# A change to a kernel

A Trainium2 kernel in Tile. Each change is traced through the code before it is run; then its result is given, and at the end why.

## The inputs

From the reference program:

~~~python
D_MODEL = 1024
BATCH = 1
SEQ = 512
DEPTH = 1
DEC_BATCH = 1
DEC_SEQ = 2048
PAST_LEN = 128
HEAD_DIM = 64
N_Q_HEADS = 8
N_KV_HEADS = 2
GQA_GROUP = N_Q_HEADS // N_KV_HEADS
D_ATTN = N_Q_HEADS * HEAD_DIM
D_KV = N_KV_HEADS * HEAD_DIM
WINDOW = 128
BLOCK = 128
POOL_WINDOWS = (2, 4, 8, 16)
N_POOL_GROUPS = len(POOL_WINDOWS)
D_POOL = 256
POOL_GROUP_DIM = D_POOL // N_POOL_GROUPS
D_HYENA = 256
HYENA_ORDER = 2
FILTER_BANDS = 16
FILTER_EMB = 1 + 2 * FILTER_BANDS
FILTER_HIDDEN = 64
N_FILTERS = 2 * HYENA_ORDER
DECAY_FAST_PCT = 0.3
DECAY_SLOW_PCT = 1.5
DECAY_TARGET = 1e-2
SHORT_CONV = 3
D_IN_PROJ = D_ATTN + 2 * D_KV + D_POOL + (HYENA_ORDER + 1) * D_HYENA
D_CAT = D_ATTN + D_POOL + D_HYENA
D_FF = 2816
FFN_CONV = 3
EPS = 1e-6
NEG_INF = -1e30
kernel_name = "hymba_style_bidir_hybrid_encoder"
~~~

The reference program's inputs, by name, type and shape:

~~~text
x_prompt: float32 [1, 512, 1024]
x_sample: float32 [1, 2048, 1024]
norm1_g: float32 [1, 1024]
w_in: float32 [1, 1024, 1792]
q_norm_g: float32 [1, 64]
k_norm_g: float32 [1, 64]
attn_sink: float32 [1, 8]
pool_w: float32 [1, 4, 64, 64]
pool_scale: float32 [1, 256]
hy_conv_w: float32 [1, 3, 768]
hy_conv_b: float32 [1, 768]
filt_w1: float32 [1, 33, 64]
filt_b1: float32 [1, 64]
filt_freq1: float32 [1, 64]
filt_w2: float32 [1, 64, 64]
filt_b2: float32 [1, 64]
filt_freq2: float32 [1, 64]
filt_w3: float32 [1, 64, 1024]
hy_bias: float32 [1, 2, 256]
out_norm_g: float32 [1, 1024]
w_out: float32 [1, 1024, 1024]
norm2_g: float32 [1, 1024]
w_ffn_in: float32 [1, 1024, 5632]
ffn_conv_w: float32 [1, 3, 5632]
ffn_conv_b: float32 [1, 5632]
w_ffn_out: float32 [1, 2816, 1024]
~~~

## The kernel

This version passes the check below. Parts that the changes do not touch are left out, as marked.

~~~python
from contextlib import ExitStack
import itertools
import math
import numpy as np
import concourse.bass as bass
import concourse.tile as tile
from concourse import mybir
from concourse._compat import with_exitstack
F32 = mybir.dt.float32
F32R = mybir.dt.float32r
AF = mybir.ActivationFunctionType
ALU = mybir.AluOpType
PSUM = bass.MemoryType.PSUM
DRAM = bass.MemoryType.DRAM
DM = 1024
KD = DM // 128
# ... lines 17 to 29 left out
        self.L = L
# ... lines 31 to 41 left out
def _shape_tables():
    t = {}
    f8 = np.float64
    k1 = np.arange(32, dtype=f8)
# ... lines 46 to 55 left out
    for nm, qs in (("s1a", (0, 2)), ("s1b", (1, 3))):
# ... lines 57 to 71 left out
    for nm, qs in (("i1a", (0, 2)), ("i1b", (1, 3))):
# ... lines 73 to 79 left out
    bias = np.where(dist[:, None, :] <= 128, -slopes[None, :, None] * dist[:, None, :], -1e30)
# ... lines 81 to 92 left out
        L, N2, J, R, G, Cp = s.L, s.N2, s.J, s.R, s.G, s.Cp
# ... lines 94 to 163 left out
TABLES = ["bias"] + [a + b for b in ("_s", "_p") for a in ("t2f", "t2i", "fix", "zt", "dec")]
DIRECT = ["x_prompt", "x_sample", "norm1_g", "w_in", "w_out", "norm2_g", "w_ffn_in", "w_ffn_out"]
def _arrays(inputs):
# ... lines 167 to 170 left out
    p = {k: t[k] for k, _ in CONST + MCONST if k in t}
# ... lines 172 to 190 left out
    out = {k: x[k] for k in DIRECT}
    for nm, lay in (("cst", CONST), ("mcst", MCONST)):
        out[nm] = np.ascontiguousarray(np.concatenate([p[k].reshape(128, n) for k, n in lay], 1))
# ... lines 194 to 200 stand in the diff
        self.ctx, self.tc, self.nc, self.d = ctx, tc, tc.nc, d
        self.dr = ctx.enter_context(tc.tile_pool(name="dr", bufs=1, space=DRAM))
        self.qkv, self.pT, self.kd, self.cat, self.x2, self.act = {}, {}, {}, {}, {}, {}
        for s in SEQS.values():
            n = s.name
            self.qkv[n] = self.dr.tile([s.L, 768], F32, name="qkv" + n)
            self.pT[n] = self.dr.tile([DM, s.L], F32, name="pT" + n)
            self.kd[n] = self.dr.tile([2, 128, 32, s.Cp], F32, name="kd" + n)
            self.cat[n] = self.dr.tile([DM, s.L], F32, name="cat" + n)
            self.x2[n] = self.dr.tile([s.L, DM], F32, name="x2" + n)
            self.act[n] = self.dr.tile([D_FF, s.L], F32, name="act" + n)
    def consts(self, c):
        nc, d = self.nc, self.d
        t = c.tile([128, sum(n for _, n in CONST)], F32, name="cst")
# ... lines 215 to 227 left out
    def mixer_consts(self, c):
        nc, d = self.nc, self.d
        t = c.tile([128, sum(n for _, n in MCONST)], F32, name="mcst")
# ... lines 231 to 242 left out
    def bank(self, i):
        return self.ps.tile([128, 512], F32, tag=f"b{i}", name=f"b{i}")
    def rotate(self, ids):
        it = itertools.cycle(ids)
        return lambda: self.bank(next(it))
# ... lines 248 to 253 stand in the diff
        nc.vector.tensor_tensor(lo, x, hi, op=ALU.subtract)
    def mm3(self, ps, lhi, llo, rhi, rlo, start, stop):
        nc = self.nc
        nc.tensor.matmul(ps, lhsT=lhi, rhs=rhi, start=start, stop=False)
        nc.tensor.matmul(ps, lhsT=lhi, rhs=rlo, start=False, stop=False)
        nc.tensor.matmul(ps, lhsT=llo, rhs=rhi, start=False, stop=stop)
    def row(self, pool, src, name):
# ... lines 261 to 277 stand in the diff
                k = k0 + i
                nc.tensor.transpose(ps[:, i * 128:i * 128 + n], xn[:n, 128 * k:128 * k + 128], self.ident[:n, :n])
            pv = ps.rearrange("p (k t) -> p k t", k=4)[:, :, :n]
            h = hi[:, k0:k0 + 4, c0:c0 + n]
            nc.scalar.activation(h, pv, AF.Copy)
            nc.vector.tensor_tensor(lo[:, k0:k0 + 4, c0:c0 + n], pv, h.bitcast(F32), op=ALU.subtract)
    def proj(self, g):
        nc, tc, d = self.nc, self.tc, self.d
        steps = [(m, [("p", 0)]) for m in (0, 1, 2, 4, 5, 6, 3)]
        starts = {0: 0, 1: 3, 2: 7, 3: 10}
        for st in range(17):
            steps.append((st % 7, [("s", c) for c in starts if starts[c] <= st < starts[c] + 7]))
        left = {}
        for _, us in steps:
            for u in us:
                left[u] = left.get(u, 0) + 1
        seen = {u: set() for u in left}
        order = list(left)
        with tc.tile_pool(name="proj", bufs=2) as pool:
            g1 = self.row(pool, d["norm1_g"][0], "g1")
            h = {}
            def prep(u):
                n, c = u
                hi = pool.tile([128, KD, 512], F32R, tag="hhi", name="hhi")
                lo = pool.tile([128, KD, 512], F32R, tag="hlo", name="hlo")
# ... lines 303 to 310 stand in the diff
                wv = d["w_in"][0, :, m * 256:m * 256 + 256].rearrange("(k p) f -> p k f", p=128)
                for k in range(0, KD, 2):
                    w = pool.tile([128, 2, 256], F32, tag="w", bufs=2, name="w")
                    nc.sync.dma_start(out=w, in_=wv[:, k:k + 2])
                    self.split(w, whi[:, k:k + 2], wlo[:, k:k + 2])
                return whi, wlo
            def unit(u, m, whi, wlo):
                n, c = u
                hi, lo = h[u]
                if m < 3:
                    for t in range(0, 4, 2):
                        o = pool.tile([128, 512], F32, tag="o", bufs=2, name="o")
                        for i in range(2):
                            ts = slice((t + i) * 128, (t + i) * 128 + 128)
                            ps = g()
                            for k in range(KD):
                                self.mm3(ps[:, :256], hi[:, k, ts], lo[:, k, ts], whi[:, k], wlo[:, k], k == 0, k == KD - 1)
                            nc.scalar.activation(o[:, i * 256:i * 256 + 256], ps[:, :256], AF.Copy)
                            yield 2600
                        r0 = c * 512 + t * 128
                        nc.sync.dma_start(
                            out=self.qkv[n][r0:r0 + 256, m * 256:m * 256 + 256].rearrange("(t p) f -> p t f", p=128),
                            in_=o.rearrange("p (t f) -> p t f", t=2))
                else:
                    for hh in range(2):
                        o = pool.tile([128, 512], F32, tag="o", bufs=2, name="o")
                        ps = g()
                        for k in range(KD):
                            fs = slice(hh * 128, hh * 128 + 128)
                            self.mm3(ps, whi[:, k, fs], wlo[:, k, fs], hi[:, k], lo[:, k], k == 0, k == KD - 1)
                        nc.scalar.activation(o, ps, AF.Copy)
                        yield 5200
                        r0 = (m - 3) * 256 + hh * 128
                        nc.sync.dma_start(out=self.pT[n][r0:r0 + 128, c * 512:c * 512 + 512], in_=o)
            bg = iter(prep(order.pop(0)))
            next(bg)
            w = load(steps[0][0])
            freed = 1
            for si, (m, us) in enumerate(steps):
# ... lines 350 to 365 stand in the diff
                        self.done.add(("qkv",) + u)
                    if not left[u]:
                        freed += 1
                    if all({3, 4, 5, 6} <= seen[v] for v in seen if v[0] == u[0]):
                        self.done.add(("pT", u[0]))
                w = wn
    def filt_sin(self, pool, ps, li, x):
        nc = self.nc
        nc.scalar.activation(x, ps, AF.Identity, scale=self.fb[:, li, 0:1], bias=self.fb[:, li, 1:2])
# ... lines 375 to 380 left out
    def spectra(self, s, a):
        nc, tc, d = self.nc, self.tc, self.d
        J, G, n = s.J, s.G, s.name
        with tc.tile_pool(name="spec" + n, bufs=2, side="right") as pool:
# ... lines 385 to 407 stand in the diff
                for j0 in range(0, J, jn):
                    dec = pool.tile([128, G, jn, 64], F32, tag="dec", bufs=2, name="dec")
# ... lines 410 to 424 left out
            yield from filters(0, kt)
            for cc in range(s.NC):
                x1 = pool.tile([128, 32, 2, 64], F32, tag="x1", bufs=1, name="x1")
                for o in range(2):
                    kv = kt[:, o].rearrange("p g j c -> p (g j) c")
                    for cs in range(0, 64, 16):
                        ps = a()
                        pv = ps.rearrange("p (j c) -> p j c", c=16)
                        nc.tensor.matmul(pv, lhsT=self.s1k, rhs=kv[:, :, cs:cs + 16], start=True, stop=True)
                        nc.vector.transpose(x1[:, :, o, cs:cs + 16].rearrange("p k c -> p c k"), pv.rearrange("p j c -> p c j"))
# ... lines 435 to 439 left out
                for kq in range(8):
# ... lines 441 to 451 left out
                    c = next(ahead, None)
                    if c:
                        yield c
                yield from ahead
    def hyena(self, s, jobs, a):
        yield from self.need(("pT", s.name))
        nc, tc, d = self.nc, self.tc, self.d
        n, L, R, G, J = s.name, s.L, s.R, s.G, s.J
# ... lines 460 to 463 left out
        with tc.tile_pool(name="hy" + n, bufs=2, side="right") as pool:
            fix = pool.tile([128, 3], F32, bufs=1, name="fix")
            nc.sync.dma_start(out=fix, in_=d["fix_" + n])
            def operand(cts, grp):
                zg = pool.tile([128, NS, R, G, 16], F32, tag=f"zg{grp}", bufs=len(jobs) if grp == 0 else 1, name=f"zg{grp}")
                def fill():
                    for ci, ct in enumerate(cts):
# ... lines 471 to 476 left out
                        r0 = 256 + grp * 256 + ct * 128
                        nc.sync.dma_start(out=x[:, 1:L + 1], in_=self.pT[n][r0:r0 + 128, :])
                        for t0 in range(0, L, 1024):
                            w = min(1024, L)
                            o = cv[:, t0:t0 + w]
                            nc.scalar.activation(o, x[:, t0 + 1:t0 + 1 + w], AF.Identity, scale=self.hcw[:, 1, kch:kch + 1],
                                                 bias=self.hcb[:, kch:kch + 1])
# ... lines 484 to 490 stand in the diff
                                nc.tensor.transpose(ps[:, r * 128:r * 128 + 128], cv[:, r0 + r::R], self.ident)
                            if G == 1:
                                nc.scalar.activation(zg[:, :, r0:r0 + 4, 0, :], ps.rearrange("p (r s c) -> p s r c", r=4, c=16), AF.Copy)
                            else:
                                pv = ps.rearrange("p (r g s c) -> p g s r c", r=4, g=2, c=16)
                                for g in range(2):
                                    nc.scalar.activation(zg[:, :, r0:r0 + 4, 2 * ci + g, :], pv[:, g], AF.Copy)
                            yield 440
                return zg, fill()
            z, fill = operand(jobs[0], 0)
            yield from fill
            for ji, cts in enumerate(jobs):
# ... lines 503 to 511 left out
                def forward(o, k0):
                    ka = pool.tile([128, nb, C], F32, tag="ka", name="ka")
                    kb = pool.tile([128, nb, C], F32, tag="kb", name="kb")
                    ksl = slice(k0, k0 + nb)
# ... lines 516 to 518 left out
                    if k0 == 0:
# ... lines 520 to 524 left out
                    ti = pool.tile([128, nb, 128], F32, tag="ti", bufs=LAG + 1, name="ti")
                    nc.sync.dma_start(out=tf, in_=d["t2f_" + n][:, ksl, :])
                    nc.sync.dma_start(out=ti, in_=d["t2i_" + n][:, ksl, :])
                    ps = a()
                    for i in range(nb):
                        nc.tensor.matmul(ps[:, i * C:i * C + C], lhsT=tf[:, i], rhs=x1[:, k0 + i], start=True, stop=True)
                    usw = pool.tile([128, 512], F32, tag="usw", name="usw")
                    nc.scalar.activation(usw[0:64], ps[64:128], AF.Copy, scale=-1.0)
                    nc.scalar.activation(usw[64:128], ps[0:64], AF.Copy)
                    t1 = pool.tile([128, 512], F32, tag="t1", bufs=LAG + 1, name="t1")
# ... lines 535 to 542 stand in the diff
                    nc.scalar.activation(x1[:, k0:k0 + nb].rearrange("p k c -> p (k c)"), ps, AF.Copy)
                for si in range(NS):
                    step1(z, si)
                    yield 860
                for o in range(2):
                    gt, fill = operand(cts, o + 1)
                    if o == 1 and ji + 1 < len(jobs):
                        znext, more = operand(jobs[ji + 1], 0)
                        fill = itertools.chain(fill, more)
                    todo = []
                    for k0 in range(0, 32, nb):
# ... lines 554 to 567 stand in the diff
                        for si in (s0, s0 + 1):
                            zt = pool.tile([128, J, G, 16], F32, tag="zt", bufs=4, name="zt")
                            nc.vector.transpose(zt.rearrange("p j g c -> p c g j"),
                                                x1[:, :, si * 16:si * 16 + 16].rearrange("p k c -> p c k"))
                            out.append(zt)
# ... lines 573 to 605 left out
                for ci, ct in enumerate(cts):
                    st = pool.tile([128, 2 * L + 2], F32, tag="hst", bufs=1, name="hst")
                    cv = st[:, :L]
                    for r0 in range(0, R, 4):
                        ps = a()
                        for r in range(4):
                            nc.tensor.transpose(ps[:, r * 128:r * 128 + 128], zf[:, r0 + r, ci * 128:ci * 128 + 128], self.ident)
                        nc.scalar.activation(cv.rearrange("p (n r) -> p r n", r=R)[:, r0:r0 + 4, :],
# ... lines 614 to 618 left out
    def pooling(self, s, a, pool):
        yield from self.need(("pT", s.name))
        nc = self.nc
        n, L = s.name, s.L
        todo = []
# ... lines 624 to 626 left out
            ob = pool.tile([128, 512], F32, tag="po", bufs=1, name="po")
            nc.scalar.activation(ob, ps, AF.Copy, scale=self.psc[:, ct:ct + 1])
            nc.sync.dma_start(out=self.cat[n][512 + ct * 128:640 + ct * 128, c * 512:c * 512 + 512], in_=ob)
        for ct in range(2):
            for c in range(L // 512):
                lo = max(0, c * 512 - 8)
                hi = min(L, c * 512 + 520)
# ... lines 634 to 657 left out
                for edge, c0, e in ((c == 0, 0, 1), (c == L // 512 - 1, 504, 9)):
                    if edge:
                        nc.vector.tensor_tensor(dd[:, c0:c0 + 8], sb[:, 8 + c0:16 + c0], self.iw[:, ct, e:e + 8], op=ALU.mult)
                        nc.vector.tensor_tensor(dd[:, c0:c0 + 8], dd[:, c0:c0 + 8], u[:, 8 + c0:16 + c0], op=ALU.subtract)
                todo.append((ct, c, dd))
                if len(todo) > 1:
                    mix(*todo.pop(0))
                yield 4300
        mix(*todo.pop(0))
    def rms64(self, pool, x, nh):
# ... lines 668 to 670 left out
        ss = pool.tile([128, 8], F32, tag="hss", bufs=2, name="hss")
        nc.vector.tensor_reduce(ss[:, :nh], sq[:, :nh], axis=mybir.AxisListType.X, op=ALU.add)
        nc.vector.tensor_scalar(ss[:, :nh], ss[:, :nh], 1.0 / 64, EPS, op0=ALU.mult, op1=ALU.add)
        r = pool.tile([128, 8], F32, tag="hr", bufs=2, name="hr")
        nc.gpsimd.tensor_tensor(r[:, :nh], ss[:, :nh], self.mhalf[:, :nh], op=ALU.pow)
        return r
    def attention(self, s, qb, tb, ob_):
        nc, tc, d = self.nc, self.tc, self.d
        n, L, NB = s.name, s.L, s.NB
        qkv = self.qkv[n].rearrange("(b p) f -> p b f", p=128)
        nch = L // 512
        with tc.tile_pool(name="at" + n, bufs=2, side="right") as pool:
            biases, keys = {}, {}
            def key_block(kv, c, b0, m, w0, khi, klo, vv):
                s0 = b0 - w0
                kt = pool.tile([128, 2, 2, 64], F32, tag="kt", name="kt")
                for i in range(2):
                    c0 = 512 + 128 * i + 64 * kv
                    nc.sync.dma_start(out=kt[:, :m, i, :], in_=qkv[:, b0:b0 + m, c0:c0 + 64])
                r = self.rms64(pool, kt[:, :m, 0, :], m)
                kn = pool.tile([128, 2, 2, 64], F32, tag="kn", bufs=1, name="kn")
# ... lines 692 to 698 stand in the diff
                sl = slice(s0 * 128, (s0 + m) * 128)
                nc.scalar.activation(khi[:, sl], ps[:, :m * 128], AF.Copy, scale=self.qk[:, 1:2])
                nc.vector.scalar_tensor_tensor(klo[:, sl], ps[:, :m * 128], self.qk[:, 1:2], khi[:, sl].bitcast(F32),
                                               op0=ALU.mult, op1=ALU.subtract)
                nc.scalar.activation(vv[:, s0:s0 + m, 0:64], kt[:, :m, 1, :], AF.Copy)
                nc.vector.tensor_tensor(vv[:, s0:s0 + m, 64:128], kt[:, :m, 1, :], vv[:, s0:s0 + m, 0:64], op=ALU.subtract)
                yield 220
            def prep(kv, c, half, first):
                w0 = 4 * c - 1
                if half == 0:
                    for cc in range(max(0, c - 1), min(nch, c + 2)):
                        yield from self.need(("qkv", n, cc))
                    khi = pool.tile([128, 768], F32R, tag="khi", name="khi")
                    klo = pool.tile([128, 768], F32R, tag="klo", name="klo")
                    vv = pool.tile([128, 6, 128], F32R, tag="vv", name="vv")
                    b0 = max(0, w0)
                    if first:
                        biases[kv] = pool.tile([128, 4, 384], F32, tag="bias", bufs=1, name="bias")
                        nc.sync.dma_start(out=biases[kv], in_=d["bias"][:, 4 * kv:4 * kv + 4, :])
                    else:
                        old = keys[kv]
                        nc.scalar.activation(khi[:, 0:256], old[0][:, 512:768], AF.Copy)
                        nc.scalar.activation(klo[:, 0:256], old[1][:, 512:768], AF.Copy)
                        nc.scalar.activation(vv[:, 0:2], old[2][:, 4:6], AF.Copy)
                        b0 = w0 + 2
                    keys[kv] = (khi, klo, vv)
                    last = min(NB, 4 * c + 5)
                    while b0 < last:
                        m = min(2, last - b0)
                        yield from key_block(kv, c, b0, m, w0, khi, klo, vv)
                        b0 += m
                qs = [pool.tile([128, 256], F32R, tag="qs", bufs=8, name="qs") for _ in range(4)]
                qt = pool.tile([128, 8, 64], F32, tag="qt", name="qt")
                b0 = 4 * c + 2 * half
                nc.sync.dma_start(out=qt.rearrange("p (b h) e -> p b (h e)", b=2),
                                  in_=qkv[:, b0:b0 + 2, kv * 256:kv * 256 + 256])
                r = self.rms64(pool, qt, 8)
# ... lines 736 to 742 stand in the diff
                        for b in range(2):
                            o = hh * 256 + b * 128
                            nc.tensor.transpose(ps[:, o:o + 128], qn[:, b * 4 + 2 * h2 + hh].rearrange("p a e -> p (a e)"),
                                                self.ident)
                    for hh in range(2):
                        st = qs[2 * h2 + hh]
                        pv = ps[:, hh * 256:hh * 256 + 256]
                        nc.scalar.activation(st, pv, AF.Copy, scale=self.qk[:, 0:1])
# ... lines 751 to 759 stand in the diff
                bs = slice((k0 - blk + 1) * 128, (k0 - blk + 1) * 128 + nk)
                ks = slice((k0 - w0) * 128, (k0 - w0) * 128 + nk)
                mx = pool.tile([128, 4], F32, tag="mx", name="mx")
                sc = []
                for h in range(4):
                    ps = qb()
                    for i, kk in enumerate((khi, klo)):
                        nc.tensor.matmul(ps[:, :nk], lhsT=qs[h][:, b * 128:b * 128 + 128], rhs=kk[:, ks],
                                         start=(i == 0), stop=(i == 1))
                    sb = pool.tile([128, 384], F32, tag="sb", bufs=12, name="sb")
                    nc.vector.tensor_tensor_reduce(sb[:, :nk], ps[:, :nk], bias[:, h, bs], 1.0, -3e38, ALU.add, ALU.max,
                                                   mx[:, h:h + 1])
                    sc.append(sb)
                    if h % 2:
                        yield 650
                sk = self.sink[:, 4 * kv:4 * kv + 4]
                nc.vector.tensor_tensor(mx, mx, sk, op=ALU.max)
                ng = pool.tile([128, 4], F32, tag="ng", name="ng")
                nc.vector.tensor_scalar(ng, mx, -1.0, None, op0=ALU.mult)
                es = pool.tile([128, 4], F32, tag="es", name="es")
                nc.vector.tensor_tensor(es, sk, mx, op=ALU.subtract)
                nc.scalar.activation(es, es, AF.Exp)
                den = pool.tile([128, 4], F32, tag="den", name="den")
                for h in range(4):
                    nc.scalar.activation(sc[h][:, :nk], sc[h][:, :nk], AF.Exp, bias=ng[:, h:h + 1],
                                         accum_out=den[:, h:h + 1])
                nc.vector.tensor_tensor(den, den, es, op=ALU.add)
                nc.vector.reciprocal(den, den)
                for h in range(4):
                    if h < 2:
                        nc.scalar.activation(sc[h][:, :nk], sc[h][:, :nk], AF.Copy, scale=den[:, h:h + 1])
# ... lines 791 to 797 stand in the diff
                if i == nkb - 1:
                    ob = pool.tile([64, 512], F32, tag="ob", name="ob")
                    nc.scalar.activation(ob, po[64:128], AF.Copy)
                    nc.vector.tensor_tensor(ob, po[0:64], ob, op=ALU.add)
                    nc.sync.dma_start(
                        out=self.cat[n][kv * 256:kv * 256 + 256, blk * 128:blk * 128 + 128].rearrange("(h p) t -> p h t", p=64),
# ... lines 804 to 810 stand in the diff
                    phi = pool.tile([128, 512], F32R, tag="phi", name="phi")
                    plo = pool.tile([128, 512], F32R, tag="plo", name="plo")
# ... lines 813 to 823 stand in the diff
            ctx = yield from prep(*units[0])
            for u, (kv, c, half, _) in enumerate(units):
                box = []
                def ahead():
# ... lines 828 to 839 stand in the diff
                            yield c2
                yield from nxt
# ... lines 842 to 848 stand in the diff
        groups = ((0, 4), (4, 6), (6, 8))
        with tc.tile_pool(name="outp" + n, bufs=2, side=side) as pool:
            wo = []
            for k in range(KD):
                hi = pool.tile([128, DM], F32R, bufs=1, name=f"owhi{k}")
                lo = pool.tile([128, DM], F32R, bufs=1, name=f"owlo{k}")
                raw = pool.tile([128, DM], F32, tag="ow", name="ow")
                nc.sync.dma_start(out=raw, in_=d["w_out"][0, k * 128:k * 128 + 128, :])
                nc.scalar.activation(hi, raw, AF.Copy, scale=self.go[:, k:k + 1])
                nc.vector.scalar_tensor_tensor(lo, raw, self.go[:, k:k + 1], hi.bitcast(F32), op0=ALU.mult, op1=ALU.subtract)
                wo.append((hi, lo))
                yield 10
            yield from self.need(("cat", n))
            def prep(t):
                ts = slice(t * 128, t * 128 + 128)
                ca = pool.tile([128, KD, 128], F32, tag="ca", name="ca")
                nc.sync.dma_start(out=ca, in_=self.cat[n][:, ts].rearrange("(k p) t -> p k t", p=128))
                x = pool.tile([128, DM], F32, tag="ox", name="ox")
                nc.sync.dma_start(out=x, in_=d["x_" + n][0, ts, :])
                sq = pool.tile([128, KD, 128], F32, tag="osq", bufs=1, name="osq")
                nc.scalar.activation(sq, ca, AF.Square)
                hi = pool.tile([128, KD, 128], F32R, tag="chi", name="chi")
                lo = pool.tile([128, KD, 128], F32R, tag="clo", name="clo")
                self.split(ca, hi, lo)
# ... lines 873 to 875 left out
                return hi, lo, x, sq
            def scale(sq):
                ps = bank()
                for i, (k0, k1) in enumerate(groups):
                    nc.tensor.matmul(ps[:, i:i + 1], lhsT=sq[:, k0], rhs=self.one, start=True, stop=True)
                ss = pool.tile([128, 3], F32, tag="oss", name="oss")
                nc.vector.tensor_scalar(ss[:, 0:1], ps[:, 0:1], 1.0 / 512, EPS, op0=ALU.mult, op1=ALU.add)
                nc.vector.tensor_scalar(ss[:, 1:3], ps[:, 1:3], 1.0 / 256, EPS, op0=ALU.mult, op1=ALU.add)
                r = pool.tile([128, 3], F32, tag="or", bufs=3, name="or")
                nc.gpsimd.tensor_tensor(r, ss, self.mhalf[:, 0:3], op=ALU.pow)
                return r
            nxt = prep(0)
            r = scale(nxt[3])
            for t in range(L // 128):
                hi, lo, x, _ = nxt
                if t + 1 < L // 128:
                    nxt = prep(t + 1)
                for h in range(2):
                    hs = slice(h * 512, h * 512 + 512)
                    for i, (k0, k1) in enumerate(groups):
                        ps = bank()
                        for k in range(k0, k1):
                            self.mm3(ps, hi[:, k], lo[:, k], wo[k][0][:, hs], wo[k][1][:, hs], k == k0, k == k1 - 1)
                        nc.vector.scalar_tensor_tensor(x[:, hs], ps, r[:, i:i + 1], x[:, hs], op0=ALU.mult, op1=ALU.add)
                        yield 650 * (k1 - k0)
                if t + 1 < L // 128:
                    r = scale(nxt[3])
                nc.sync.dma_start(out=self.x2[n][t * 128:t * 128 + 128, :], in_=x)
                self.done.add(("x2", n, t))
    def ffn_prep(self, s, side, hs, h0, h1, bank):
        n = s.name
# ... lines 907 to 919 stand in the diff
        hi, lo = hs
        for f in range(NF):
            cvs = []
            for part in range(2):
# ... lines 924 to 928 left out
                self.split(w, whi, wlo)
                cv = pool.tile([128, T], F32, tag="cv", bufs=3, name="cv")
                for a, b, c0, c1 in cuts:
                    ps = bank()
                    for k in range(KD):
                        self.mm3(ps[:, :c1 - c0], whi[:, k], wlo[:, k], hi[:, k, c0 - h0:c1 - h0], lo[:, k, c0 - h0:c1 - h0],
                                 k == 0, k == KD - 1)
                    nc.scalar.activation(cv[:, a - t0:b - t0], ps[:, a - c0:b - c0], AF.Identity, scale=self.fcw[:, 1, m:m + 1],
                                         bias=self.fcb[:, m:m + 1])
                    for tap in (0, 2):
                        x, y = max(a, 1 - tap), min(b, L + 1 - tap)
                        o = cv[:, x - t0:y - t0]
                        nc.vector.scalar_tensor_tensor(o, ps[:, x + tap - 1 - c0:y + tap - 1 - c0], self.fcw[:, tap, m:m + 1], o,
                                                       op0=ALU.mult, op1=ALU.add)
                    yield 5200 * (c1 - c0) / 512
                if part == 0:
                    nc.scalar.activation(cv, cv, AF.Gelu)
                cvs.append(cv)
            nc.vector.tensor_tensor(cvs[0], cvs[0], cvs[1], op=ALU.mult)
            nc.sync.dma_start(out=self.act[n][f * 128:f * 128 + 128, t0:t0 + T], in_=cvs[0])
    def wo_load(self, dst, f, raw):
        for h in range(2):
            hs = slice(h * 512, h * 512 + 512)
            r = raw()
            self.nc.sync.dma_start(out=r, in_=self.d["w_ffn_out"][0, f * 128:f * 128 + 128, hs])
            self.split(r, dst[:, 0, hs], dst[:, 1, hs])
        self.wo[f] = (dst[:, 0], dst[:, 1])
    def act_split(self, pool, raw, tag, bufs):
        hi = pool.tile([128, 512], F32R, tag=tag + "h", bufs=bufs, name=tag + "h")
        lo = pool.tile([128, 512], F32R, tag=tag + "l", bufs=bufs, name=tag + "l")
        self.split(raw, hi, lo)
        return hi, lo
    def ffn_out_half(self, s, pool):
        nc, d = self.nc, self.d
        n = s.name
        for h in range(2):
            hs = slice(h * 512, h * 512 + 512)
            bs = [self.bank(i) for i in range(4)]
            for f in range(NF):
# ... lines 968 to 970 left out
                hi, lo = self.act_split(pool, raw, "a", 3)
                raw = pool.tile([128, 512], F32, tag="rw", bufs=3, name="rw")
                nc.sync.dma_start(out=raw, in_=d["w_ffn_out"][0, fs, hs])
                whi, wlo = self.act_split(pool, raw, "w", 3)
                for t in range(4):
                    ts = slice(t * 128, t * 128 + 128)
                    self.mm3(bs[t], hi[:, ts], lo[:, ts], whi, wlo, f == 0, f == NF - 1)
                yield 2600
            for t in range(4):
                self.residual(pool, bs[t], n, t * 128, hs)
    def residual(self, pool, ps, n, r0, hs):
        nc = self.nc
        x = pool.tile([128, 512], F32, tag="yx", bufs=3, name="yx")
        nc.sync.dma_start(out=x, in_=self.x2[n][r0:r0 + 128, hs])
        nc.vector.tensor_tensor(x, ps, x, op=ALU.add)
        nc.sync.dma_start(out=self.d["y_" + n][0, r0:r0 + 128, hs], in_=x)
    def ffn_out(self, s, pool):
# ... lines 988 to 995 left out
        bs = {}
        for u, f0 in order:
            if f0 == 0:
                bs[u] = [[self.bank(4 * (u % 2) + 2 * t + h) for h in range(2)] for t in range(2)]
# ... lines 1000 to 1002 left out
            hi, lo = self.act_split(pool, raw.rearrange("p f t -> p (f t)"), "a", 3)
            for i in range(2):
                whi, wlo = self.wo[f0 + i]
                for t in range(2):
                    ts = slice(i * 256 + t * 128, i * 256 + t * 128 + 128)
                    for h in range(2):
                        hh = slice(h * 512, h * 512 + 512)
                        self.mm3(bs[u][t][h], hi[:, ts], lo[:, ts], whi[:, hh], wlo[:, hh], f0 + i == 0, f0 + i == NF - 1)
            if f0 + 2 == NF:
# ... lines 1012 to 1032 stand in the diff
        self.done.add(key)
        return
        yield
# ... lines 1036 to 1042 stand in the diff
        self.consts(c)
        g, a = self.rotate((0, 1, 2)), self.rotate((3, 4, 5, 6, 7))
        att = (self.rotate((3, 4)), self.rotate((5, 6)), self.rotate((7,)))
        with tc.tile_pool(name="mconst", bufs=1) as mc:
            self.mixer_consts(mc)
            a4 = self.rotate((4, 5, 6, 7))
# ... lines 1049 to 1058 stand in the diff
                    yield from self.ffn_prep(P, "left", hs, 0, 512, g)
                    along = self.pooling(S, g, pool)
                    for i, c in enumerate(self.ffn_in(P, pool, hs, 0, 0, 512, ((0, 512, 0, 512),), g)):
# ... lines 1062 to 1069 stand in the diff
            side = self.drive(chain(self.proj(g), self.out_proj(P, g, "left"), ffn_p()), side, RATIO)
        with tc.tile_pool(name="hA", bufs=1) as pa:
            def big(pool):
                return pool.tile([128, 2, KD * 1026], F32R, tag="h", name="h")
            def hview(t):
                return [t[:, i, :KD * 1026].rearrange("p (k t) -> p k t", k=KD) for i in range(2)]
            hA = hview(big(pa))
# ... lines 1077 to 1084 stand in the diff
            fb, pbk = self.rotate((0, 1, 2, 3, 4)), self.rotate((5, 6, 7))
            with tc.tile_pool(name="ffw", bufs=1) as pool:
# ... lines 1087 to 1094 stand in the diff
                    return [t[:, i * 2 * DM:(i + 1) * 2 * DM].rearrange("p (a b) -> p a b", a=2) for i in range(8)]
                def load():
                    for f, v in enumerate(wviews(wA)):
                        self.wo_load(v, f, raw)
                        yield 4000
                def raw():
                    return po.tile([128, 512], F32, tag="rw", bufs=2, name="rw")
                po = self.ctx.enter_context(tc.tile_pool(name="ffo", bufs=1, side="right"))
                self.drive(self.ffn_in(S, pool, hB, 1022, 1024, 1024, cuts[1], fb), load(), 0.1)
            with tc.tile_pool(name="woB", bufs=1) as pw:
# ... lines 1105 to 1107 left out
                for f in range(16, NF):
                    self.wo_load(pw.tile([128, 2, DM], F32R, name=f"wo{f}"), f, raw)
                self.ffn_out(S, po)
@with_exitstack
def trunk_kernel(ctx: ExitStack, tc: tile.TileContext, names, aps):
    d = dict(zip(names, aps))
    d["x_s"], d["x_p"] = d["x_sample"], d["x_prompt"]
    Trunk(ctx, tc, d).run()
def kernel(**inputs):
    import concourse.bacc as bacc
    from concourse.bass_utils import run_bass_kernel_spmd
# ... lines 1119 to 1121 left out
    for k, a in vals.items():
        arrays[f"in_{k}_dram"] = a
        aps.append(nc.dram_tensor(f"in_{k}_dram", a.shape, mybir.dt.from_np(a.dtype), kind="ExternalInput").ap())
    order = list(vals)
    for i, (k, L) in enumerate((("y_p", 512), ("y_s", 2048))):
        aps.append(nc.dram_tensor(f"out_{i}_dram", (1, L, DM), F32, kind="ExternalOutput").ap())
        order.append(k)
# ... lines 1129 to 1132 left out
~~~

## The check

Each version is built for the chip and then run in the instruction-level simulator with its race detector on. The run must end, and the outputs must be finite and agree with the reference within bounds. A version can fail by a data race, a semaphore race, a deadlock, NaN or inf, wrong values, a read of memory that it has not written, or a refusal by the build. The simulator fills memory that was never written with NaN and refuses most reads of bytes that still belong to an earlier tile. Tile gives a tile its slot at its first write; tiles of one tag take their slots in the order in which the code first writes them, while other ready work may be reordered; a deadlock over slots is found when the kernel is built. The race detector takes semaphore waits and drains, with what follows from them, as order. Queue order serves between TensorE's matmuls and transposes, except in the row-tile case below; on another engine it does not order a compute instruction's write after an earlier compute instruction's read, whatever the distance. It also counts as data races, when nothing orders them, two engines on one PSUM bank and 32-partition quadrant, reads included; two matmuls from different row tiles of one tiling mode into one bank and quadrant; and two Pool instructions in which different Q7 cores both read or both write the same 16 partitions, the cores being counted from each operand's start partition. A wait on an engine's compute instruction covers its earlier compute instructions. Most reads of SBUF or PSUM bytes last written under another tensor's name are refused, padding included.

## Change 1, to the kernel above

~~~diff
--- before.py
+++ after.py
@@ -194,7 +194,10 @@
     out.update({k: t[k] for k in TABLES})
     return out
 RATIO = 0.9
-LAG = 2
+CAP = 8000
+T_NORM, T_SIN, T_RMS, T_SM, T_PT, T_INV, T_CONV, T_EV = 6500, 6000, 7000, 9000, 2500, 4500, 9000, 2500
+ORDER = "sp ap pp hp cp as_ ss hs bs cs os"
+LAG = 1
 NXB = 1
 class Trunk:
     def __init__(self, ctx, tc, d):
@@ -248,6 +251,9 @@
     def need(self, key):
         while key not in self.done:
             yield None
+    def until(self, t):
+        while self.now < t:
+            yield None
     def split(self, x, hi, lo):
         nc = self.nc
         nc.scalar.activation(hi, x, AF.Copy)
@@ -261,17 +267,20 @@
         t = pool.tile([128, DM], F32, bufs=1, name=name)
         self.nc.sync.dma_start(out=t, in_=src.rearrange("(o f) -> o f", o=1).to_broadcast([128, DM]))
         return t
-    def norm_t(self, pool, g, src, n, hi, lo, c0, bank):
+    def norm(self, pool, g, src, n, bufs):
         nc = self.nc
-        x = pool.tile([128, DM], F32, tag="nx", bufs=NXB, name="nx")
+        x = pool.tile([128, DM], F32, tag="nx", bufs=bufs, name="nx")
         nc.sync.dma_start(out=x[:n], in_=src)
-        xn = pool.tile([128, DM], F32, tag="nxn", bufs=NXB, name="nxn")
+        xn = pool.tile([128, DM], F32, tag="nxn", bufs=bufs, name="nxn")
         ss = pool.tile([128, 1], F32, tag="ss", bufs=3, name="ss")
         nc.scalar.activation(xn[:n], x[:n], AF.Square, accum_out=ss[:n])
         nc.vector.tensor_scalar(ss[:n], ss[:n], 1.0 / DM, EPS, op0=ALU.mult, op1=ALU.add)
         r = pool.tile([128, 1], F32, tag="rr", bufs=3, name="rr")
         nc.gpsimd.tensor_tensor(r[:n], ss[:n], self.mhalf[:n, 0:1], op=ALU.pow)
         nc.vector.scalar_tensor_tensor(xn[:n], x[:n], r[:n], g[:n], op0=ALU.mult, op1=ALU.mult)
+        return xn
+    def norm_t(self, xn, n, hi, lo, c0, bank):
+        nc = self.nc
         for k0 in range(0, KD, 4):
             ps = bank()
             for i in range(4):
@@ -303,8 +312,11 @@
                 h[u] = (hi, lo)
                 for t in range(4):
                     r0 = c * 512 + t * 128
-                    self.norm_t(pool, g1, d["x_" + n][0, r0:r0 + 128, :], 128, hi, lo, t * 128, g)
-                    yield
+                    xn = self.norm(pool, g1, d["x_" + n][0, r0:r0 + 128, :], 128, NXB)
+                    if u != steps[0][1][0]:
+                        yield from self.until(self.now + T_NORM)
+                    self.norm_t(xn, 128, hi, lo, t * 128, g)
+                    yield 900
             def load(m):
                 whi = pool.tile([128, KD, 256], F32R, tag="whi", name="whi")
                 wlo = pool.tile([128, KD, 256], F32R, tag="wlo", name="wlo")
@@ -350,16 +362,20 @@
                 wn = load(steps[si + 1][0]) if si + 1 < len(steps) else None
                 for u in us:
                     if left[u] == 7 and si:
-                        for _ in bg or ():
-                            pass
+                        for c in bg or ():
+                            yield c
                         bg = None
                     if bg is None and freed and order:
                         freed -= 1
                         bg = prep(order.pop(0))
                     for c in unit(u, m, *w):
-                        if bg is not None and next(bg, 0) == 0:
-                            bg = None
                         yield c
+                        if bg is not None:
+                            c = next(bg, 0)
+                            if c == 0:
+                                bg = None
+                            elif c:
+                                yield c
                     left[u] -= 1
                     seen[u].add(m)
                     if {0, 1, 2} <= seen[u]:
@@ -385,23 +401,36 @@
             h2 = pool.tile([128, J, 2, 64], F32, tag="h2", bufs=1, name="h2")
             nc.gpsimd.memset(h2[0:64, :, :, 32:64], 0.0)
             nc.gpsimd.memset(h2[64:128, :, :, 0:32], 0.0)
-            for i in range(s.L // 512):
+            def first(i):
                 zt = pool.tile([66, 512], F32, tag="zt", bufs=1, name="zt")
                 nc.sync.dma_start(out=zt, in_=d["zt_" + n][:, i * 512:i * 512 + 512])
                 ps = a()
                 nc.tensor.matmul(ps, lhsT=self.w1, rhs=zt, start=True, stop=True)
-                x = pool.tile([128, 512], F32, tag="xa", bufs=2, name="xa")
+                x = pool.tile([128, 512], F32, tag="xa", bufs=3, name="xa")
                 self.filt_sin(pool, ps, 0, x)
                 nc.scalar.activation(x, x, AF.Sin)
+                return i, x, self.now + T_SIN
+            def second(i, x, _):
                 ps = a()
                 nc.tensor.matmul(ps, lhsT=self.w2, rhs=x, start=True, stop=True)
-                x = pool.tile([128, 512], F32, tag="xa", bufs=2, name="xa")
+                x = pool.tile([128, 512], F32, tag="xa", bufs=3, name="xa")
                 self.filt_sin(pool, ps, 1, x)
                 xv = x.rearrange("p (j b n) -> p j b n", b=2, n=32)
                 for h in range(2):
                     r = slice(64 * h, 64 * h + 64)
                     nc.scalar.activation(h2[r, 8 * i:8 * i + 8, :, 32 * h:32 * h + 32], xv[r], AF.Sin)
-                yield 1720
+            half = None
+            for i in range(s.L // 512 + 1):
+                nxt = None
+                if i < s.L // 512:
+                    nxt = first(i)
+                    yield 860
+                if half:
+                    yield from self.until(half[2])
+                    second(*half)
+                    yield 860
+                half = nxt
+            yield from self.until(self.now + T_SIN)
             jn = 512 // (128 * G)
             w3v = self.w3.rearrange("p o (g c) -> p o g c", g=G)
             def filters(cc, kt):
@@ -484,7 +513,7 @@
                             for tap in (0, 2):
                                 nc.vector.scalar_tensor_tensor(o, x[:, t0 + tap:t0 + tap + w], self.hcw[:, tap, kch:kch + 1], o,
                                                                op0=ALU.mult, op1=ALU.add)
-                        yield 0
+                        yield from self.until(self.now + T_CONV)
                         for r0 in range(0, R, 4):
                             ps = a()
                             for r in range(4):
@@ -535,8 +564,8 @@
                     nc.vector.tensor_tensor(t1, ps, ka.rearrange("p k c -> p (k c)"), op=ALU.mult)
                     nc.vector.tensor_tensor(usw, usw, kb.rearrange("p k c -> p (k c)"), op=ALU.mult)
                     nc.vector.tensor_tensor(t1, t1, usw, op=ALU.add)
-                    return k0, ti, t1
-                def inverse(k0, ti, t1):
+                    return k0, ti, t1, self.now + T_INV
+                def inverse(k0, ti, t1, _):
                     ps = a()
                     for i in range(nb):
                         nc.tensor.matmul(ps[:, i * C:i * C + C], lhsT=ti[:, i], rhs=t1[:, i * C:i * C + C], start=True, stop=True)
@@ -554,14 +583,17 @@
                         todo.append(forward(o, k0))
                         yield 860
                         for _ in range(2):
-                            yield next(fill, 0)
+                            yield next(fill, 0) or 0
                         if len(todo) > LAG:
+                            yield from self.until(todo[0][3])
                             inverse(*todo.pop(0))
                             yield 860
                     yield from fill
                     for t in todo:
+                        yield from self.until(t[3])
                         inverse(*t)
                         yield 860
+                    yield from self.until(self.now + T_EV)
                     zf = z.rearrange(flat).rearrange("p (r f) -> p r f", r=R)
                     def back(s0):
                         out = []
@@ -692,7 +724,7 @@
                 nc.vector.tensor_tensor(kn[:, :m], kt[:, :m, 0:1, :].to_broadcast([128, m, 2, 64]),
                                         r[:, :m].rearrange("p (m a b) -> p m a b", a=1, b=1).to_broadcast([128, m, 2, 64]),
                                         op=ALU.mult)
-                yield 0
+                yield from self.until(self.now + T_RMS)
                 ps = tb()
                 for i in range(m):
                     nc.tensor.transpose(ps[:, i * 128:i * 128 + 128], kn[:, i].rearrange("p a b -> p (a b)"), self.ident)
@@ -736,7 +768,7 @@
                 qn = pool.tile([128, 8, 2, 64], F32, tag="qn", bufs=1, name="qn")
                 nc.vector.tensor_tensor(qn, qt.rearrange("p m (a e) -> p m a e", a=1).to_broadcast([128, 8, 2, 64]),
                                         r.rearrange("p (m a b) -> p m a b", a=1, b=1).to_broadcast([128, 8, 2, 64]), op=ALU.mult)
-                yield 0
+                yield from self.until(self.now + T_RMS)
                 for h2 in range(2):
                     ps = tb()
                     for hh in range(2):
@@ -751,9 +783,10 @@
                         nc.vector.scalar_tensor_tensor(st[64:128], pv[64:128], self.qk[64:128, 0:1],
                                                        st[64:128].bitcast(F32), op0=ALU.mult, op1=ALU.subtract)
                     yield 450
-                return (keys[kv], biases[kv], qs)
+                return (keys[kv], biases[kv], qs, self.now + T_EV)
             def scores(kv, blk, b, ctx):
-                (khi, klo, vv), bias, qs = ctx
+                (khi, klo, vv), bias, qs, t = ctx
+                yield from self.until(t)
                 w0 = 4 * (blk // 4) - 1
                 k0, k1 = max(0, blk - 1), min(NB, blk + 2)
                 nk = (k1 - k0) * 128
@@ -791,7 +824,7 @@
                     else:
                         nc.vector.tensor_scalar(sc[h][:, :nk], sc[h][:, :nk], den[:, h:h + 1], None, op0=ALU.mult)
                 for i in range(k1 - k0):
-                    todo.append((kv, blk, sc, vv[:, k0 + i - w0, :], i, k1 - k0))
+                    todo.append((kv, blk, sc, vv[:, k0 + i - w0, :], i, k1 - k0, self.now + T_SM))
             def product(po, phi, plo, v, i, nkb, kv, blk):
                 nc.tensor.matmul(po, lhsT=v, rhs=phi, start=(i == 0), stop=False)
                 nc.tensor.matmul(po, lhsT=v, rhs=plo, start=False, stop=(i == nkb - 1))
@@ -804,7 +837,8 @@
                         in_=ob.rearrange("p (h t) -> p h t", h=4))
             def outputs(keep):
                 while len(todo) > keep:
-                    kv, blk, sc, v, i, nkb = todo.pop(0)
+                    kv, blk, sc, v, i, nkb, t = todo.pop(0)
+                    yield from self.until(t)
                     ps = tb()
                     for h in range(4):
                         nc.tensor.transpose(ps[:, h * 128:h * 128 + 128], sc[h][:, i * 128:i * 128 + 128], self.ident)
@@ -813,11 +847,14 @@
                     nc.scalar.activation(phi, ps, AF.Copy)
                     nc.vector.tensor_tensor(plo, ps, phi, op=ALU.subtract)
                     if open_:
-                        product(*open_.pop())
+                        t, args = open_.pop()
+                        yield 430
+                        yield from self.until(t)
+                        product(*args)
                     if i == 0:
                         self.po = ob_()
-                    open_.append((self.po, phi, plo, v, i, nkb, kv, blk))
-                    yield 900
+                    open_.append((self.now + T_PT, (self.po, phi, plo, v, i, nkb, kv, blk)))
+                    yield 430
             todo, open_ = [], []
             units = [(kv, c, half, c == g) for g in range(0, nch, 2) for kv in range(2)
                      for c in range(g, min(g + 2, nch)) for half in range(2)]
@@ -828,12 +865,7 @@
                     box.append((yield from prep(*units[u + 1])))
                 nxt = ahead() if u + 1 < len(units) else iter(())
                 for b in range(2):
-                    for cost in scores(kv, 4 * c + 2 * half + b, b, ctx):
-                        yield cost
-                        c2 = next(nxt, None)
-                        if c2:
-                            yield c2
-                    for cost in outputs(6):
+                    for cost in itertools.chain(scores(kv, 4 * c + 2 * half + b, b, ctx), outputs(6)):
                         yield cost
                         c2 = next(nxt, None)
                         if c2:
@@ -842,7 +874,7 @@
                 if box:
                     ctx = box[0]
             yield from outputs(0)
-            product(*open_.pop())
+            product(*open_.pop()[1])
     def out_proj(self, s, bank, side):
         nc, tc, d = self.nc, self.tc, self.d
         n, L = s.name, s.L
@@ -907,13 +939,19 @@
         hi, lo = hs
         with self.tc.tile_pool(name=f"ffp{n}{h0}", bufs=2, side=side) as pool:
             g2 = self.row(pool, self.d["norm2_g"][0], "g2")
-            t = h0
-            while t < h1:
-                e = min(h1, t // 128 * 128 + 128)
-                yield from self.need(("x2", n, t // 128))
-                self.norm_t(pool, g2, self.x2[n][t:e, :], e - t, hi, lo, t - h0, bank)
-                t = e
-                yield 1200
+            t, last = h0, None
+            while t < h1 or last:
+                nxt = None
+                if t < h1:
+                    e = min(h1, t // 128 * 128 + 128)
+                    yield from self.need(("x2", n, t // 128))
+                    nxt = (self.norm(pool, g2, self.x2[n][t:e, :], e - t, 2), e - t, hi, lo, t - h0, bank), self.now + T_NORM
+                    t = e
+                if last:
+                    yield from self.until(last[1])
+                    self.norm_t(*last[0])
+                    yield 900
+                last = nxt
     def ffn_in(self, s, pool, hs, h0, t0, T, cuts, bank):
         nc, d = self.nc, self.d
         n, L = s.name, s.L
@@ -1012,21 +1050,26 @@
                 for t in range(2):
                     for h in range(2):
                         self.residual(pool, bs[u][t][h], n, u * 256 + t * 128, slice(h * 512, h * 512 + 512))
-    @staticmethod
-    def drive(main, side, ratio):
+    def drive(self, main, side, ratio):
         debt = 0.0
         for c in main:
             if c is None:
-                next(side)
+                c = next(side, -1) if side is not None else None
+                if c == -1:
+                    side = c = None
+                self.now += 200 if c is None else c
                 continue
+            self.now += c
             debt += c * ratio
             while side is not None and debt > 0:
                 c = next(side, -1)
                 if c is None:
-                    debt = 0.0
-                elif c < 0:
+                    debt = min(debt, CAP)
+                    break
+                if c < 0:
                     side = None
                 else:
+                    self.now += c
                     debt -= c + 50
         return side
     def mark(self, *key):
@@ -1036,7 +1079,7 @@
     def run(self):
         tc, nc = self.tc, self.nc
         S, P = SEQS["s"], SEQS["p"]
-        self.done = set()
+        self.done, self.now = set(), 0.0
         chain = itertools.chain
         c = self.ctx.enter_context(tc.tile_pool(name="const", bufs=1))
         self.ps = self.ctx.enter_context(tc.tile_pool(name="ps", bufs=1, space=PSUM))
@@ -1049,10 +1092,12 @@
             def pool_p():
                 with tc.tile_pool(name="pool", bufs=2, side="right") as pool:
                     yield from self.pooling(P, a, pool)
-            side = chain(self.spectra(P, a), self.attention(P, *att), pool_p(), self.hyena(P, [[0, 1]], a),
-                         self.mark("cat", "p"), self.attention(S, *att), self.spectra(S, a4),
-                         self.hyena(S, [[0], [1]], a4), self.need(("b", "s")), self.mark("cat", "s"),
-                         self.out_proj(S, a4, "right"))
+            parts = dict(sp=lambda: self.spectra(P, a), ap=lambda: self.attention(P, *att), pp=pool_p,
+                         hp=lambda: self.hyena(P, [[0, 1]], a), cp=lambda: self.mark("cat", "p"),
+                         as_=lambda: self.attention(S, *att), ss=lambda: self.spectra(S, a4),
+                         hs=lambda: self.hyena(S, [[0], [1]], a4), bs=lambda: self.need(("b", "s")),
+                         cs=lambda: self.mark("cat", "s"), os=lambda: self.out_proj(S, a4, "right"))
+            side = chain(*(parts[k]() for k in ORDER.split()))
             def ffn_p():
                 with tc.tile_pool(name="ffwp", bufs=1) as pool:
                     hs = [pool.tile([128, KD, 512], F32R, name=f"hp{i}") for i in range(2)]
@@ -1062,8 +1107,7 @@
                         yield c
                         if i % 2:
                             next(along, None)
-                    for _ in along:
-                        pass
+                    yield from along
                     self.done.add(("b", "s"))
                 with tc.tile_pool(name="ffop", bufs=1) as pool:
                     yield from self.ffn_out_half(P, pool)
@@ -1077,8 +1121,7 @@
             prep = self.ffn_prep(S, "left", hA, 0, 1026, g)
             if side is not None:
                 prep = self.drive(side, prep, 0.3)
-            for _ in prep or ():
-                pass
+            self.drive(prep or (), None, 0)
             pb = self.ctx.enter_context(tc.tile_pool(name="hB", bufs=1, side="right"))
             cuts = (((0, 343, 0, 344), (343, 685, 342, 686), (685, 1024, 684, 1026)),
                     ((1024, 1365, 1022, 1366), (1365, 1707, 1364, 1708), (1707, 2048, 1706, 2048)))
@@ -1087,8 +1130,7 @@
                 hB = hview(big(pb))
                 prep = self.drive(self.ffn_in(S, pool, hA, 0, 0, 1024, cuts[0], fb),
                                   self.ffn_prep(S, "right", hB, 1022, 2048, pbk), 0.1)
-                for _ in prep or ():
-                    pass
+                self.drive(prep or (), None, 0)
                 self.wo = {}
                 wA = big(pa).rearrange("p a b -> p (a b)")
                 def wviews(t):
~~~

### Trace

1. Hunks in order.
 - Constants: `CAP`, the `T_*` values, `ORDER`; `LAG` goes from 2 to 1, which resizes tags `ti` and `t1` (`bufs=LAG + 1`).
 - `until` yields None while `self.now < t`.
 - `norm_t` is split into `norm` (tags `nx`, `nxn`, `ss`, `rr`) and `norm_t` (transposes, a bank, `hi`/`lo`).
 - `proj.prep` waits between the halves; the `proj` loop yields before stepping `bg` and passes costs on.
 - `spectra`: `first`/`second`, `xa` with 3 bufs.
 - `hyena`: waits in `fill`, a fourth tuple element, waits before `inverse`.
 - `attention`: waits, longer tuples in `ctx`, `todo` and `open_`.
 - `ffn_prep`: one-ahead norm, `nx`/`nxn` with 2 bufs.
 - `drive` becomes a method with a clock; `run` builds the side from `ORDER` and drains through `drive`.

2. `until` and `drive`: can the clock stand still? A main that yields None causes `self.now += 200 if c is None else c`, where `c` is the side's result, or None with no side. If both wait, each round adds 200, so a wait of 9000 ends after at most 45 rounds. A side that yields None inside the debt loop reaches `break`, and main continues with its cost added. `self.drive(prep or (), None, 0)` also gains 200 per None. Zero costs from `or 0` lower `debt` by 50, so that loop ends. No Python hang through `until`.

3. `need` pairs. Main waits for `("cat", "p")`; the side sets it at `cp`, after `sp ap pp hp`, which need only pT and qkv of the prompt, both from `proj`. The side waits at `bs` for `("b", "s")`, set by main after `ffn_in(P)`, which waits on nothing later than `cp`. `ORDER` lists the same eleven parts as the old chain, and each name is a key of `parts`. There is no circle.

4. `proj`, first trips. `steps[0][1][0]` is `("p", 0)`, so its prep has no wait. `next(bg)` writes columns 0..127 of `hi`/`lo`. Unit m=0 uses `ts` 0..127, yields 2600, and the loop then does `c = next(bg, 0)`, which writes columns 128..255 and yields 900. Only then does the unit resume and read 128..255. The same follows for 256 and 384. The yield moved before the step, but the step still precedes the next resume. The fourth step exhausts `bg`.

5. Are sample chunks ready when used? `order` is p0, s0..s3. At step 1 `freed` is 1, so s0 starts; it may be half done at step 7, where `left[u] == 7` drains it, passing None to `drive`. p0 finished at step 6 and made `freed` 1, so s1 starts in step 7. At step 10 s1 is drained. s0 ends at st 6, so s2 starts during s1's unit at st 7 and is drained before its own. s1 ends at st 9, so s3 starts at st 10 in s2's unit. Every sample `h[u]` exists and is complete before its first `unit`. Only one `bg` lives at a time, so `nx`/`nxn` with NXB=1 serve one row block each.

6. `spectra`. For the prompt: i=0 runs `first(0)`, i=1 runs `second`. For the sample's middle trip: `first(2)` writes x2, while `second` for 1 reads x1 and writes a new x. Three `xa` are live, and bufs is 3. The next `first` takes the slot of x1, last read by an already emitted matmul. The last trip, i=4, has `nxt = None`. `h2` columns 8i..8i+7 are all written before `filters`. Banks from `a()` are evacuated inside each function without a yield. The growth is 2048 bytes; the pool's total cannot be formed because the lines are left out.

7. `hyena` with LAG=1. Trip 0: todo 1, no inverse. Trip 1: forward writes a second `t1`/`ti`, todo 2, inverse of trip 0 leaves 1. Trip 2 takes the slot of trip 0. At most two are live against `bufs=2`. `todo[0][3]` and `t[3]` index the new time, and `inverse(k0, ti, t1, _)` takes four values. Could `fill` be unfinished when `gt` is read? `yield next(fill, 0) or 0` may spend its turns on waits, but `yield from fill` stands after the loop, before the rest. The `hst` tile is held over `until` where it was already held over `yield 0`.

8. `attention`. `todo` tuples have seven elements and are unpacked into seven; `open_` holds `(t, args)`, and the tail uses `open_.pop()[1]`. Is a PSUM tile overtaken? `ps = tb()` is transposed into and read into `phi` and `plo` before `yield 430`. `po` in bank 7 stays open over entries, but `self.po = ob_()` follows the product of the previous block, so tag b7 is written in the order of release. `phi`/`plo`: entry n+1 is written before product n, two live, bufs 2; entry n+2 comes after product n.

9. The `ahead` work now runs inside these waits. Does that make a slot circle? Its `kn` is bufs 1 with one `prep` at a time. `qs` has 8 against 4+4. The bias for kv1 waits for scores of blocks 6 and 7, which use older `khi`, `qs` and banks 3/4, none of them dependent on the new bias. A third `vv` may be emitted before block 3's last product, but that product needs only older `vv`, `phi` and bank 7. The blocked write has no successor that its holder needs, so ready work proceeds. `yield from nxt` ensures `box` is filled.

10. `ffn_prep`. Trip 0: `norm` for rows 0..127, no `norm_t`. Trip 1: second norm, then `norm_t` of the first; two `nxn` live, bufs 2. Last for h1=1026: `e - t` is 2; the next trip has `nxt = None`, transposes those 2 columns, and `last` becomes None. A partial tile reads `xn[:n]`, written by the same `[:n]`. All of `hi`/`lo` is written before `ffn_in`.

11. Space beside `hA`. `outp` right: 65,536 (wo) + 8,192 each for `ow`, `ca`, `ox`, `chi`, `clo` + 4,096 (`osq`) = 110,592. `hA` is 65,664. `ffp` is 4,096 + 8,192 + 8,192 = 20,480. The sum is 196,736 before constants and small tiles, against about 212,992 usable per the SBUF page of the Trainium skill. About 16,000 bytes remain; the `CONST` list is left out, but its named members (identity, convolution taps and gains) are small. The total is not within 5 KiB of the limit on what is printed.

12. Could a slower side still need `mconst` after it closes? Main costs about 35 × 10,400 + 41,600 + 228,800 + 114,400 and more, near 790,000; the side before `bs` is roughly 420,000 by cost, and its waits appear to sum below the clock's run. This is an estimate with left-out costs. `hyena` S itself starts only after `proj` ends, because pT of the sample finishes there, so it does not meet that pool. Banks: `ffn_out_half` holds 0..3 while the late side uses `a4`, 4..7.

13. Weighing. The arithmetic is unchanged; only emission order and slot counts move. Tile derives waits from the emitted order, and no read was found ahead of its write. The riskiest new access is the `proj` unit's read of `hi` behind a stepped `bg`, closed by `c = next(bg, 0)` standing before the unit's next resume and by the drain at `left[u] == 7`. The remaining doubt is the side's pace against the closing of `mconst` and the unprinted pool sizes. A pass is forecast.

Verdict before the run: it passes the check (chance of passing: 77 in 100).

### Result

The version passed the check.

## Why change 1 passed

A near version read memory that it had not written, or went out of bounds:

~~~text
RuntimeError: Attempt to read data for sbuf tensor hhi_95 (id: 11) accessed memory that's uninitialized
~~~

From that version to this one:

~~~diff
--- before.py
+++ after.py
@@ -314,5 +314,5 @@
                     r0 = c * 512 + t * 128
                     xn = self.norm(pool, g1, d["x_" + n][0, r0:r0 + 128, :], 128, NXB)
-                    if order_done:
+                    if u != steps[0][1][0]:
                         yield from self.until(self.now + T_NORM)
                     self.norm_t(xn, 128, hi, lo, t * 128, g)
@@ -355,8 +355,6 @@
                         r0 = (m - 3) * 256 + hh * 128
                         nc.sync.dma_start(out=self.pT[n][r0:r0 + 128, c * 512:c * 512 + 512], in_=o)
-            order_done = []
             bg = iter(prep(order.pop(0)))
             next(bg)
-            order_done.append(1)
             w = load(steps[0][0])
             freed = 1
~~~

The place where it could most easily have broken is the first unit of `proj`. `next(bg)` fills only columns 0..127 of `hi`/`lo` for `("p", 0)`, and the unit at step 0 then reads the other three blocks in turn. The drain `if left[u] == 7 and si` does not help there, because `si` is 0. So each single `c = next(bg, 0)` must fill the next 128 columns before the unit resumes. `if u != steps[0][1][0]:` ensures that: this chunk's prep has no `until`, so one step runs `norm` and `norm_t` and yields 900.

The near version tested `order_done` instead, and `order_done.append(1)` ran right after the first `next(bg)`. The second step then issued `norm` and yielded None from `until` before `norm_t`. `elif c:` ignores None, so the unit resumed and read columns 128..255 of `hi` with no write emitted before it. The message names `hhi_95` as uninitialized, which fits; the exact matmul is likely, not printed. The sample chunks may wait, since the drain completes them before their first unit.

The deciding rule is that a consumer emitted before its producer gets no dependency on it. The message confirms that the bytes were unwritten.

The trace in hindsight. Step 4 decided it, with `("p", 0)`, "so its prep has no wait", and the count of one 128-column block per step; step 5 correctly counted the drains for s0 to s3. Step 5 dates two starts one step late: `freed += 1` stands inside `for u in us`, so s2 starts in s1's unit at st 6 and s3 in s2's unit at st 9; the drains are as it says. Step 12 gives a false reason: pT of the sample is complete at st 13, before `proj` ends; `hyena` S waits longer because `attention` S stands ahead of it in `ORDER` and needs the qkv of chunk 3, which is complete at st 16. Step 13 named the right access, but of its closing lines only `c = next(bg, 0)` protects step 0, and that only with the missing wait of step 4; the drain needs `si` above 0. Step 12's "roughly 420,000" is a guess over left-out costs, and step 11 lacks `CONST`; steps 6 and 7 also touch left-out lines. The pass settles the space, the closing of `mconst` and the slot order for this build; nothing about the chip was run.

To carry over. When a wait is put inside a generator that a consumer advances one step at a time, check for each consumer, the first trip above all, that one step still emits the write it reads next, or that a drain covers it.
